# Transformer layer with gated delta-rule heads and windowed attention with sinks

A Trainium2 kernel in raw Bass, and a series of changes to it. Each change is traced through the code, then its result is given.

The kernel splits the transposed input and the weights into high and low parts, so that each `w_in` projection runs as three matmuls per contraction tile into one of two dense PSUM banks. Four delta-rule heads follow, each in four slots of 512 tokens; a slot turns k, q and v by transposes, inverts a triangular matrix in six levels and steps a state through four chunks, while the projections of the next slot fill gaps on the tensor engine. Four attention pairs then run on the same buffers, and a last loop projects, adds the residual and normalises. Each engine runs its own instruction stream, and hand-written semaphore counts, many of them computed by `Counter.at`, order producers and consumers. The decay rows take a detour: a transpose in `bank[5]` is copied to `g_turned`, stored to `g_rows` in DRAM, and loaded back broadcast over the partitions.

## The inputs

The reference program's inputs, by name, type and shape:

~~~text
x: float32 [1, 2048, 1024]
w_in: float32 [1, 1024, 3336]
conv_w: float32 [1, 4, 1536]
a_log: float32 [1, 4]
dt_bias: float32 [1, 4]
norm_w: float32 [1, 128]
sinks: float32 [1, 8]
w_out: float32 [1, 1024, 1024]
ln_g: float32 [1, 1024]
ln_b: float32 [1, 1024]
~~~

## The kernel

This version passes the check below. Parts that the changes do not touch are left out, as marked.

~~~python
import math
from contextlib import ExitStack
import numpy as np
import concourse.bass as bass
from concourse import mybir
F32 = mybir.dt.float32
F32R = mybir.dt.float32r
U8 = mybir.dt.uint8
ALU = mybir.AluOpType
ACT = mybir.ActivationFunctionType
P = 128
T = 2048
D = 1024
KT = D // P
AH = 4
CONV = 4
UNIT = 512
SBS = T // UNIT
CH = UNIT // P
NT = T // P
LEVELS = 6
PAIRS = 4
BD = 64
ALPHA = 2.0 ** 0.25
LN_EPS, RMS_EPS, L2_EPS = 1e-5, 1e-6, 1e-6
MASKED = -(2.0 ** 100)
EXP_LN_SET = "natural_log_exp_and_others"
N_CONST = 10
LOWEST = -3.0e38
COPY_AT = {4: [[0], [], [1], [2, 3]], 2: [[], [], [0], [1]], 0: [[]] * 4}
SPLIT_PARTS = ((0, 0), (0, 1), (1, 0))
LEVEL_FILL = [[(0, 2), (1, 2)], [(1, 4)], [(1, 4)], [(1, 5)], [(1, 5)], [(1, 4)],
              [(2, 4)], [(2, 4)], [(2, 4)], [(2, 4)], [(2, 4)], []]
RAW_COPY_AT = (0, 2, 5)
START_FILL = (6, 8, 5, 3)
STEP_FILL = [([(2, 4)], [(3, 3)], [(3, 1)])] + [([(3, 2)], [(3, 3)], [(3, 1)])] * (CH - 1)
END_FILL = 2
TURN_O_AFTER = 0
CONV_AT = [[], [(0, 0), (0, 1)], [(0, 2), (0, 3)], [(1, 0), (1, 1)], [(1, 2), (1, 3)], []]
V_CONV_AT = [(0, 1), (1, 2), (1, 2), (1, 0)]
class Counter:
    def __init__(self, sem, per, start=0):
        self.sem, self.per, self.start = sem, per, start
    def at(self, slot, k):
        h, sb = slot
        return h * (SBS * self.per) + (self.start + sb * self.per + k)
def n_keys(j, s, i):
    return P if s == 0 and i == 0 else 2 * P
def next_slot(slot):
    h, sb = slot
    return (h, sb + 1) if sb < SBS - 1 else (h + 1, 0)
def build_layer(nc, xT, x, w_in, w_ba, conv_w, a_log, dt_bias, norm_w, sinks, w_out, ln_g, ln_b,
                c_tri, c_ident, c_masks, c_dist, c_slope, y_spill, g_rows, out):
    ctx = ExitStack()
    with ctx:
        def sb(name, shape, dt=F32):
            return ctx.enter_context(nc.sbuf_tensor(name, shape, dt))
        def sem(name):
            return ctx.enter_context(nc.semaphore(name))
        def counter(name, per):
            return Counter(sem(name), per)
        from_one = []
        def sem_from_one(name):
            from_one.append(sem(name))
            return from_one[-1]
        def counter_from_one(name, per):
            return Counter(sem_from_one(name), per, start=1)
        bank = [ctx.enter_context(nc.psum_tensor(f"bank{i}", [P, 512], F32)) for i in range(8)]
        dense_bank = bank[0:2]
        half_bank = bank[2:4]
        turn_bank = bank[4:6]
        xr = sb("xr", [P, 2, KT, T], F32R)
        w = sb("w", [P, 4, 2, KT, P], F32R)
        w_raw = sb("w_raw", [P, 2, KT * P])
        ident = sb("ident", [P, P])
        tri = sb("tri", [P, P])
        eps = sb("eps", [P, 2])
        closed = sb("closed", [P, P])
        masks = sb("masks", [P, 1 + LEVELS, P], U8)
        first, levels = masks[:, 0], masks[:, 1:]
        ones = sb("ones", [P, P])
        convw_all = sb("convw_all", [P, AH + 1, 3, CONV])
        convw = sb("convw", [P, 3, CONV])
        normw = sb("normw", [P, 1])
# ... lines 85 to 88 left out
        G_, EG, BETA, NBETA, EKD, EGT = range(6)
# ... lines 90 to 92 left out
        conv_in = sb("conv_in", [P, 3, CONV - 1 + UNIT])
        kq = sb("kq", [P, 2, 2, UNIT])
        v_ch = sb("v_ch", [P, UNIT])
        z_raw = sb("z_raw", [P, UNIT])
# ... lines 97 to 125 left out
        v_tok = work[:, 4:8].rearrange("p a t n -> p (a t) n")
        q_in = [kq[:, i, 0] for i in range(2)]
        z_in = [kq[:, i, 1] for i in range(2)]
        score = conv_in[:].rearrange("p a n -> p (a n)")[:, 0:4 * 256].rearrange("p (r h n) -> p r h n", r=2, h=2)
        p_turned = [np_buf[:, i] for i in range(2)]
        bias = z_raw[:].rearrange("p (h n) -> p h n", h=2)
        dist = cols_all[:].rearrange("p h c t -> p (h c t)")[:, 0:2 * P]
        SLOPE, SINK, NSINK = range(3)
# ... lines 134 to 145 left out
        x_tile = [work[:, 4 + 2 * i:6 + 2 * i].rearrange("p a t n -> p (a t n)") for i in range(2)]
        res = [kq[:, i].rearrange("p a n -> p (a n)") for i in range(2)]
        gain = np_buf[:].rearrange("p a t n -> p (a t n)")
        shift = conv_in[:].rearrange("p a n -> p (a n)")[:, 0:D]
# ... lines 150 to 177 left out
        gate_ready = counter("gate_ready", 1)
        qtok_done = counter("qtok_done", 1)
        kk_done = counter("kk_done", 2)
        ktok_done = counter("ktok_done", 1)
# ... lines 182 to 203 left out
        g_turn_done = sem("g_turn_done")
        g_turned_ready = sem("g_turned_ready")
        g_stored = sem("g_stored")
        g_row_in = counter("g_row_in", 16)
# ... lines 208 to 264 left out
        def halves(buf):
            return [buf[:, 0:2], buf[:, 2:4]]
        def tiles(b, n=CH):
            return b[:, 0:n * P].rearrange("p (t n) -> p t n", n=P)
        def per_tile(col, n=CH):
            return col.unsqueeze(2).to_broadcast([P, n, P])
        def settle(engine):
            engine.sem_inc(passed[engine], 1)
        def dense(c, sbn, steps, place=None):
            place = c if place is None else place
            for s in steps:
                k, part = divmod(s, 3)
                wp, xp = SPLIT_PARTS[part]
                ins = nc.tensor.matmul(dense_bank[c % 2][:], w[:, place, wp, k, :],
                                       xr[:, xp, k, sbn * UNIT:(sbn + 1) * UNIT],
                                       start=(s == 0), stop=(s == 3 * KT - 1))
            return ins
        def count_b(unit, c):
            j, s = unit
            if type(j) is int and j == 0:
                return 64 + 4 * s + c + 1
            return j * 8 + (72 + 2 * s + c + 1)
        def next_tiles(j, s):
            nxt = next_slot((j, s))
            if type(j) is int and j == 0 and s < SBS - 1:
                return nxt, [(0, "k"), (1, "v"), (2, "q"), (3, "z")]
            if type(j) is int and j == PAIRS - 1 and s == SBS - 1:
                return nxt, []
            return nxt, [(0, "q"), (1, "z")]
        def attention_units(engine, program):
            for s in range(SBS):
                program(0, s)
            with engine.Fori(1, PAIRS - 1) as j:
                for s in range(SBS):
                    program(j, s)
            for s in range(SBS):
                program(PAIRS - 1, s)
        block = ctx.enter_context(nc.Block())
        @block.sync
        def _(sp):
            for one in from_one:
                sp.sem_inc(one, 1)
            def load_x(n):
                sbn, k2 = divmod(n, 4)
                if n >= 4:
                    sp.wait_ge(x_split, n - 3)
                sp.dma_start(x_stage[n % 4],
                             xT[2 * k2 * P:(2 * k2 + 2) * P, sbn * UNIT:(sbn + 1) * UNIT]
                             .rearrange("(k p) t -> p k t", p=P)).then_inc(x_in[n % 4], 16)
            def load_w(c, tile):
                sp.dma_start(w_raw[:, c % 2], tile).then_inc(w_landed[c % 2], 16)
# ... lines 316 to 324 left out
            for n in range(4, 16):
                load_x(n)
            sp.wait_ge(g_turned_ready, 1)
            sp.dma_start(g_rows[0:AH * NT], g_turned).then_inc(g_stored, 16)
            sp.dma_start(g_rows[AH * NT:(AH + 1) * NT], g_turned[0:NT]).then_inc(g_stored, 16)
            with sp.Fori(0, AH) as h:
                def load_next_w(c):
                    sp.wait_ge(w_ready, h * 4 + (4 + c - 1))
                    settle(sp)
                    load_w(c, w_in[bass.ds(h * 4 + (4 + c), 1)].rearrange("a p n -> (a p) n"))
                def store_y(s):
                    sp.wait_ge(y_out_ready.sem, y_out_ready.at((h, s), 1))
                    settle(sp)
                    sp.dma_start(y_spill[bass.ds(h, 1), :, s * UNIT:(s + 1) * UNIT].rearrange("a p n -> (a p) n"),
                                 y_out[:, s % 2]).then_inc(y_spilled[s % 2], 16)
# ... lines 340 to 349 left out
            def attention_unit(j, s):
                if s == 0 and not (type(j) is int and j == PAIRS - 1):
                    for c in range(2):
                        sp.wait_ge(w_ready, j * 2 + (19 + c))
                        settle(sp)
                        load_w(c, w_in[bass.ds(j * 2 + (20 + c), 1)].rearrange("a p n -> (a p) n"))
                if type(j) is int and j == PAIRS - 1:
                    for k in ((0, 1), (2, 3, 4, 5), (6, 7), ())[s]:
                        load_wo(k)
# ... lines 359 to 367 left out
            def load_wo(k):
                if k < 2:
                    sp.wait_ge(w_ready, 25 + k)
                else:
                    sp.wait_ge(wo_split, k - 1)
                sp.dma_start(w_raw[:, k % 2], w_out[k]).then_inc(w_landed[k % 2], 16)
            y_tiles = y_spill.rearrange("c p (t n) -> t p c n", n=P)
            def load_y_tile(t, i):
                sp.dma_start(y_tile[i], y_tiles[bass.ds(t, 1)].rearrange("a p c n -> (a p) c n")).then_inc(y_in[i], 16)
            def load_x_tile(t, i):
                sp.dma_start(x_tile[i], x[bass.ds(t * P, P)]).then_inc(xt_in[i], 16)
# ... lines 379 to 385 left out
            def store_tile(t2, i):
                t = t2 * 2 + i
                sp.wait_ge(shifted, t + 1)
                settle(sp)
                sp.dma_start(out[bass.ds(t * P, P)], res[i]).then_inc(out_sent[i], 16)
# ... lines 391 to 406 left out
        def _(pool):
            def split(c, landed, count):
                hi = w[:, c, 0].rearrange("p k n -> p (k n)")
                lo = w[:, c, 1].rearrange("p k n -> p (k n)")
                pool.wait_ge(w_landed[c % 2], landed)
                settle(pool)
                nc.gpsimd.tensor_scalar(hi, w_raw[:, c % 2], 1.0, None, ALU.mult).then_inc(w_high, 1)
                pool.wait_ge(w_high, count)
                nc.gpsimd.tensor_tensor(lo, w_raw[:, c % 2], hi, ALU.subtract).then_inc(w_ready, 1)
# ... lines 416 to 419 left out
            with pool.Fori(0, AH) as h:
                def clear_t(s):
                    pool.wait_ge(y_ready.sem, y_ready.at((h, s), 0))
                    settle(pool)
                    nc.gpsimd.tensor_copy(t_inv, ident[:].unsqueeze(1).to_broadcast([P, CH, P]))\
                        .then_inc(t_cleared.sem, 1)
                def split_next(c):
                    pool.wait_ge(dense_done.sem, dense_done.at((h, 3), c + 1))
                    split(c, h * 32 + 16 * (2 + c // 2 + 1), h * 4 + (4 + c + 1))
# ... lines 429 to 438 left out
                split(c, 16 * 11, 21 + c)
            with pool.Fori(1, PAIRS - 1) as j:
                for c in range(2):
                    pool.wait_ge(dense_done.sem, count_b((j, SBS - 1), c))
                    split(c, j * 16 + 16 * 11, j * 2 + (21 + c))
            for k in range(KT):
                pool.wait_ge(w_landed[k % 2], 16 * (14 + k // 2))
                pool.wait_ge(dense_done.sem, count_b((PAIRS - 1, k // 4), 1))
                raw = w_raw[:, k % 2].rearrange("p (a n) -> p a n", a=2)
                nc.gpsimd.tensor_scalar(wo_rows[k][:, 0], raw, 1.0, None, ALU.mult).then_inc(wo_high, 1)
                pool.wait_ge(wo_high, k + 1)
                nc.gpsimd.tensor_tensor(wo_rows[k][:, 1], raw, wo_rows[k][:, 0], ALU.subtract).then_inc(wo_split, 1)
            pool.wait_ge(gb_in, 32)
            with pool.Fori(0, NT // 2) as t2:
                for i in range(2):
                    pool.wait_ge(normed, t2 * 2 + (i + 1))
                    nc.gpsimd.tensor_tensor(res[i], res[i], gain, ALU.mult).then_inc(scaled, 1)
                    pool.wait_ge(scaled, t2 * 2 + (i + 1))
                    nc.gpsimd.tensor_tensor(res[i], res[i], shift, ALU.add).then_inc(shifted, 1)
        @block.tensor
        def _(pe):
            def project_first(c):
                pe.wait_ge(w_ready, c + 1)
                if c >= 2:
                    pe.wait_ge(raw_copied.sem, c - 1)
                for k2 in range(4):
                    pe.wait_ge(x_split, k2 + 1)
                    ins = dense(c, 0, range(6 * k2, 6 * k2 + 6))
                ins.then_inc(dense_done.sem, 1)
            project_first(0)
            project_first(1)
            pe.wait_ge(const_ready, 4)
            for sbn in range(SBS):
                pe.wait_ge(x_split, 4 * (sbn + 1))
                for n in range(24):
                    k, part = divmod(n, 3)
                    wp, xp = SPLIT_PARTS[part]
                    last = nc.tensor.matmul(bank[2 + sbn][0:2 * AH], ba_w[:, wp, k, :],
                                            xr[:, xp, k, sbn * UNIT:(sbn + 1) * UNIT], start=(n == 0), stop=(n == 23))
                last.then_inc(ba_projected, 1)
            project_first(2)
            for i in range(NT):
                pe.wait_ge(ba_copied, i // CH + 1)
                last = nc.tensor.transpose(bank[6][:, i * 8:(i + 1) * 8], ba_ch[:, i * P:(i + 1) * P],
                                           ident[0:2 * AH, 0:2 * AH])
            last.then_inc(ba_done, 1)
            project_first(3)
            pe.wait_ge(g_ready, 1)
            g_cols = pre[:, 5].rearrange("p h t -> p (h t)")
            nc.tensor.matmul(bank[3][:, 0:AH * NT], tri[:], g_cols, start=True, stop=True).then_inc(g_sums, 1)
            nc.tensor.matmul(bank[4][:, 0:AH * NT], ones[:], g_cols, start=True, stop=True).then_inc(g_sums, 1)
            pe.wait_ge(g_copied, 1)
            nc.tensor.transpose(bank[5][0:AH * NT, 0:P], pre[:, 2].rearrange("p h t -> p (h t)"), ident[:])\
                .then_inc(g_turn_done, 1)
            pe.wait_ge(g_turned_ready, 1)
            def turn_o(unit):
                pe.wait_ge(o_scaled_ready.sem, o_scaled_ready.at(unit, 1))
                for i in range(CH):
                    ins = nc.tensor.transpose(bank[6][:, i * P:(i + 1) * P], o_scaled[:, i], ident[:])
                ins.then_inc(ot_done.sem, 1)
            def slot_program(h, s):
                me = (h, s)
                nxt = next_slot(me)
                sbn = (s + 1) % SBS
                par = s % 2
                done = [0, 0, 0, 0]
                def fill(c, n):
                    a = done[c]
                    if a == 0:
                        if sbn == 0:
                            pe.wait_ge(w_ready, h * 4 + (4 + c + 1))
                        if c >= 2:
                            pe.wait_ge(raw_copied.sem, raw_copied.at(nxt, c - 1))
                        else:
                            pe.wait_ge(raw_copied.sem, raw_copied.at(me, c + 3))
                    ins = dense(c, sbn, range(a, a + n))
                    done[c] = a + n
                    if done[c] == 24:
                        ins.then_inc(dense_done.sem, 1)
                pe.wait_ge(prep_ready.sem, prep_ready.at(me, 1))
                if s > 0:
                    pe.wait_ge(o_ready.sem, o_ready.at(me, 0))
                    pe.wait_ge(state_ready.sem, state_ready.at(me, 0))
                for i in range(CH):
                    ins = nc.tensor.transpose(bank[5][:, i * P:(i + 1) * P], kq[:, par, 0, i * P:(i + 1) * P], ident[:])
                ins.then_inc(ktok_done.sem, 1)
                for i in range(CH):
                    ins = nc.tensor.transpose(bank[7][:, i * P:(i + 1) * P], kq[:, par, 1, i * P:(i + 1) * P], ident[:])
                ins.then_inc(qtok_done.sem, 1)
                for hf in range(2):
                    for i in range(2):
                        t = 2 * hf + i
                        ins = nc.tensor.matmul(half_bank[hf][:, i * 256:(i + 1) * 256],
                                               kq[:, par, 0, t * P:(t + 1) * P], kq[:, par, :, t * P:(t + 1) * P],
                                               start=True, stop=True)
                    ins.then_inc(kk_done.sem, 1)
                    if hf == TURN_O_AFTER and s > 0:
                        turn_o((h, s - 1))
                fill(0, START_FILL[0])
                pe.wait_ge(prep_ready.sem, prep_ready.at(me, 2))
                pe.wait_ge(y_out_ready.sem, y_out_ready.at(me, 0))
                for i in range(CH):
                    ins = nc.tensor.transpose(bank[6][:, i * P:(i + 1) * P], v_ch[:, i * P:(i + 1) * P], ident[:])
                ins.then_inc(vtok_done.sem, 1)
                fill(0, START_FILL[1])
                for hf in range(2):
                    pe.wait_ge(zp_ready.sem, zp_ready.at(me, 2 * hf + 2))
                    for i in range(2):
                        ins = nc.tensor.transpose(half_bank[hf][:, i * P:(i + 1) * P], p_buf[:, 2 * hf + i], ident[:])
                    ins.then_inc(zt_done.sem, 1)
                fill(0, START_FILL[2])
                for hf in range(2):
                    pe.wait_ge(t1_ready.sem, t1_ready.at(me, hf + 1))
                    for i in range(2):
                        ins = nc.tensor.transpose(half_bank[hf][:, i * P:(i + 1) * P], t_inv[:, 2 * hf + i], ident[:])
                    ins.then_inc(y1_done.sem, 1)
                fill(0, START_FILL[3])
                for l in range(LEVELS):
                    for hf in range(2):
                        if l == 0:
                            pe.wait_ge(y1_copied.sem, y1_copied.at(me, hf + 1))
                        else:
                            pe.wait_ge(y_ready.sem, y_ready.at(me, 2 * (l - 1) + hf + 1))
                        for i in range(2):
                            t = 2 * hf + i
                            ins = nc.tensor.matmul(half_bank[hf][:, i * P:(i + 1) * P], n_buf[:, t], y_inv[:, t],
                                                   start=True, stop=True)
                        ins.then_inc(p_done.sem, 1)
                        if l > 0:
                            if l == 1:
                                pe.wait_ge(k_dec_ready.sem, k_dec_ready.at(me, 1))
                            for i in range(2):
                                ins = nc.tensor.transpose(turn_bank[hf][:, i * P:(i + 1) * P],
                                                          y_inv[:, 2 * hf + i], ident[:])
                            ins.then_inc(turn_done.sem, 1)
                    for c, n in LEVEL_FILL[2 * l]:
                        fill(c, n)
                    for hf in range(2):
                        pe.wait_ge(p_copied.sem, p_copied.at(me, 2 * l + hf + 1))
                        if l > 0:
                            pe.wait_ge(t_copied.sem, t_copied.at(me, 2 * (l - 1) + hf + 1))
                        for i in range(2):
                            t = 2 * hf + i
                            ins = nc.tensor.matmul(half_bank[hf][:, i * P:(i + 1) * P], t_inv[:, t], p_buf[:, t],
                                                   start=True, stop=True)
                        ins.then_inc(yy_done.sem, 1)
                    for c, n in LEVEL_FILL[2 * l + 1]:
                        fill(c, n)
                for i in range(CH):
# ... lines 588 to 591 left out
                    pe.wait_ge(state_ready.sem, state_ready.at(me, i))
                    nc.tensor.matmul(bank[5][:, 0:P], kq[:, par, 0, i * P:(i + 1) * P], state[:],
                                     start=True, stop=True).then_inc(ks_done.sem, 1)
                    nc.tensor.matmul(bank[6][:, 0:P], kq[:, par, 1, i * P:(i + 1) * P], state[:],
                                     start=True, stop=True).then_inc(qs_done.sem, 1)
                    for c, n in STEP_FILL[i][0]:
# ... lines 598 to 600 left out
                    pe.wait_ge(resid_ready.sem, resid_ready.at(me, i + 1))
                    nc.tensor.matmul(bank[5][:, 0:P], y_inv[:, i], resid[:], start=True, stop=True)\
                        .then_inc(tr_done.sem, 1)
                    for c, n in STEP_FILL[i][1]:
                        fill(c, n)
                    pe.wait_ge(v_new_ready.sem, v_new_ready.at(me, i + 1))
                    nc.tensor.matmul(bank[5][:, 0:P], k_dec[:, i], v_new[:], start=True, stop=True)\
                        .then_inc(kv_done.sem, 1)
                    nc.tensor.matmul(bank[7][:, 0:P], pt[:, i], v_new[:], start=True, stop=True)\
                        .then_inc(o_done.sem, 1)
                    for c, n in STEP_FILL[i][2]:
# ... lines 612 to 619 left out
            def attention_unit(j, s):
# ... lines 621 to 625 left out
                def fill(n):
                    for _ in range(min(n, todo - done[0])):
                        c, step = divmod(done[0], 24)
                        if step == 0:
                            if sbn == 0:
                                pe.wait_ge(w_ready, j * 2 + (21 + c))
                            pe.wait_ge(raw_copied.sem, count_b(nxt, c) - 2)
                        ins = dense(c, sbn, [step], place=kinds[c][0])
                        done[0] += 1
                        if step == 23:
                            ins.then_inc(dense_done.sem, 1)
                first = type(j) is int and j == 0 and s == 0
                def scores(i):
                    qt = s * CH + i
                    k0 = max(qt - 1, 0) * P
                    n = (qt + 1) * P - k0
                    for hd in range(2):
                        rows = slice(hd * BD, (hd + 1) * BD)
                        if i >= 2:
                            pe.wait_ge(max_ready.sem, max_ready.at(me, 2 * (i - 2) + hd + 1))
                        nc.tensor.matmul(bank[2 + 2 * (i % 2) + hd][:, 0:n], q_in[s % 2][rows, i * P:(i + 1) * P],
                                         k_ch[rows, k0:k0 + n], start=True, stop=True).then_inc(score_done.sem, 1)
                def turn(i):
                    pe.wait_ge(p_scaled.sem, p_scaled.at(me, 2 * i + 2))
                    if i > 0:
                        pe.wait_ge(p_turned_ready.sem, p_turned_ready.at(me, i))
                    for hd in range(2):
                        for kb in range(1 if (s, i) == (0, 0) else 2):
                            q = 2 * hd + kb
                            ins = nc.tensor.transpose(bank[6][:, q * P:(q + 1) * P],
                                                      score[:, i % 2, hd, kb * P:(kb + 1) * P], ident[:])
                    ins.then_inc(p_turn_done.sem, 1)
                def values(i):
                    qt = s * CH + i
                    kbs = [0] if qt == 0 else [0, 1]
                    pe.wait_ge(p_turned_ready.sem, p_turned_ready.at(me, i + 1))
                    for hd in range(2):
                        for kb in kbs:
                            ins = nc.tensor.matmul(bank[7][hd * BD:(hd + 1) * BD, i * P:(i + 1) * P],
                                                   v_tok[:, max(qt - 1, 0) + kb, hd * BD:(hd + 1) * BD],
                                                   p_turned[i % 2][:, 2 * hd + kb],
                                                   start=(kb == kbs[0]), stop=(kb == kbs[-1]))
                    ins.then_inc(pv_done.sem, 1)
                if type(j) is int and j == 0 and s == 0:
                    pe.wait_ge(moved, 4)
                else:
                    pe.wait_ge(raw_copied.sem, count_b(me, 2 if (type(j) is int and j == 0) else 0))
                if not first:
                    pe.wait_ge(max_ready.sem, max_ready.at(me, 0))
                    pe.wait_ge(p_turned_ready.sem, p_turned_ready.at(me, 0))
                if type(j) is int and j == 0:
                    for i in range(CH):
                        ins = nc.tensor.transpose(bank[6][:, i * P:(i + 1) * P], v_ch[:, i * P:(i + 1) * P], ident[:])
                    ins.then_inc(vt_done.sem, 1)
                scores(0)
                scores(1)
                f = todo // 24 * 3
                fill(2 * f)
                if type(j) is int and j == 0:
                    pe.wait_ge(vt_copied.sem, s + 1)
                turn(0)
# ... lines 687 to 704 left out
            def project_tiles(t2, first):
                for i in range(2):
                    pe.wait_ge(y_low, t2 * 2 + (i + 1))
                    for half in range(2):
                        if not first:
                            pe.wait_ge(res_ready, t2 * 4 + (2 * i + half - 3))
                        for n in range(3 * KT):
                            k, part = divmod(n, 3)
                            wp, yp = SPLIT_PARTS[part]
                            ins = nc.tensor.matmul(bank[2 * i + half][:], y_split[i][:, yp, k],
                                                   wo_rows[k][:, wp, half],
                                                   start=(n == 0), stop=(n == 3 * KT - 1))
# ... lines 717 to 721 left out
        def _(act):
            for dst, src in ((ident[:], c_ident), (tri[:], c_tri), (ba_raw[:], w_ba), (masks_raw, c_masks),
                             (convw_all[:, 0:AH], conv_w), (normw[:], norm_w),
                             (dtb[:], dt_bias), (alog[:], a_log),
                             (pair_all[:, :, SLOPE], c_slope), (pair_all[:, :, SINK], sinks)):
                act.dma_start(dst, src).then_inc(const_in, 16)
            act.preload_act_table_set(EXP_LN_SET)
            def x_high_part(n):
                sbn, k2 = divmod(n, 4)
                act.wait_ge(x_in[n % 4], 16 * (n // 4 + 1))
                nc.scalar.activation(xr[:, 0, 2 * k2:2 * k2 + 2, sbn * UNIT:(sbn + 1) * UNIT], x_stage[n % 4], ACT.Copy)\
                    .then_inc(x_high, 1)
            def copy_raw(unit, c):
                act.wait_ge(dense_done.sem, dense_done.at(unit, c + 1))
                dst = conv_in[:, c, CONV - 1:] if c < 3 else z_raw[:]
                nc.scalar.activation(dst, dense_bank[c % 2][:], ACT.Copy).then_inc(raw_copied.sem, 1)
            for n in range(8):
                x_high_part(n)
            copy_raw((0, 0), 0)
            for n in range(8, 10):
                x_high_part(n)
            copy_raw((0, 0), 1)
            for n in range(10, 16):
                x_high_part(n)
            copy_raw((0, 0), 2)
            act.wait_ge(const_in, 16 * N_CONST)
            nc.scalar.activation(ea[:], alog[:], ACT.Exp).then_inc(pre_act, 1)
            act.wait_ge(pre_dve, 4)
            nc.scalar.activation(pre[:, 2], pre[:, 1], ACT.Exp, scale=-1.0).then_inc(pre_act, 1)
            nc.scalar.activation(pre[:, 3], pre[:, 6], ACT.Exp, scale=-1.0).then_inc(pre_act, 1)
            act.wait_ge(pre_act, 2)
            nc.scalar.activation(pre[:, 4], pre[:, 2], ACT.Ln, bias=1.0).then_inc(pre_act, 1)
            copy_raw((0, 0), 3)
            act.wait_ge(g_diff, 2)
            nc.scalar.activation(cols_all[:, :, EG], cols_all[:, :, G_], ACT.Exp).then_inc(pre_act, 1)
            nc.scalar.activation(cols_all[:, :, EKD], pre[:, 4], ACT.Exp).then_inc(pre_act, 1)
            nc.scalar.activation(cols_all[:, :, EGT], bank[4][:, 0:AH * NT].rearrange("p (h t) -> p h t", h=AH),
                                 ACT.Exp).then_inc(pre_act, 1)
            def prepare(unit, s):
                kq_s = kq[:, s % 2].rearrange("p a n -> p (a n)")
                act.wait_ge(conv_ready.sem, conv_ready.at(unit, 2))
                nc.scalar.activation(kq_s, kq_s, ACT.Silu).then_inc(prep_ready.sem, 1)
                act.wait_ge(conv_ready.sem, conv_ready.at(unit, 3))
                nc.scalar.activation(v_ch[:], v_ch[:], ACT.Silu).then_inc(prep_ready.sem, 1)
            def load_g_row(unit, row):
                rows = g_rows[bass.ds(row, CH)].rearrange("t n -> (t n)")
                act.dma_start(decay.rearrange("p t n -> p (t n)"), rows.partition_broadcast(P)).then_inc(g_row_in.sem, 16)
            prepare((0, 0), 0)
            act.wait_ge(g_stored, 32)
            load_g_row((0, 0), 0)
            def slot_program(h, s):
                me = (h, s)
                nxt = next_slot(me)
                if s == 0:
                    act.preload_act_table_set(EXP_LN_SET)
                def squares(a, turned, src, dst):
                    act.wait_ge(turned.sem, turned.at(me, 1))
                    for i in range(CH):
                        nc.scalar.activation(dst[:, i], src[:, i * P:(i + 1) * P], ACT.Square,
                                             accum_out=sums_sq[:, a, i:i + 1]).then_inc(kq_ss_ready.sem, 1)
                squares(0, ktok_done, bank[5], n_buf)
                act.wait_ge(kq_ss_ready.sem, kq_ss_ready.at(me, CH))
                nc.scalar.activation(ln_ss[:, 0], sums_sq[:, 0], ACT.Ln, bias=eps[:, 0:1]).then_inc(ln_ready.sem, 1)
                act.wait_ge(ln_ready.sem, ln_ready.at(me, 1))
                nc.scalar.activation(r_k[:], ln_ss[:, 0], ACT.Exp, scale=-0.5).then_inc(rk_ready.sem, 1)
                squares(1, qtok_done, bank[7], p_buf)
                act.wait_ge(gdiff_ready.sem, gdiff_ready.at(me, CH))
                nc.scalar.activation(decay, decay, ACT.Exp).then_inc(decay_ready.sem, 1)
                act.wait_ge(kq_ss_ready.sem, kq_ss_ready.at(me, 2 * CH))
                nc.scalar.activation(ln_ss[:, 1], sums_sq[:, 1], ACT.Ln, bias=eps[:, 0:1]).then_inc(ln_ready.sem, 1)
                act.wait_ge(ln_ready.sem, ln_ready.at(me, 2))
                nc.scalar.activation(rq2[:], ln_ss[:, 1], ACT.Exp, scale=-1.0).then_inc(rk_ready.sem, 1)
                for hf in range(2):
                    act.wait_ge(y1_done.sem, y1_done.at(me, hf + 1))
                    nc.scalar.activation(halves(y_inv)[hf], tiles(half_bank[hf], 2), ACT.Copy)\
                        .then_inc(y1_copied.sem, 1)
                act.wait_ge(zp_ready.sem, zp_ready.at(me, 4))
                load_g_row(nxt, h * NT + (s + 1) * CH)
                for l in range(LEVELS):
                    for hf in range(2):
                        act.wait_ge(p_done.sem, p_done.at(me, 2 * l + hf + 1))
                        nc.scalar.activation(halves(p_buf)[hf], tiles(half_bank[hf], 2), ACT.Copy)\
                            .then_inc(p_copied.sem, 1)
                        if l > 0:
                            act.wait_ge(turn_done.sem, turn_done.at(me, 2 * (l - 1) + hf + 1))
                            nc.scalar.activation(halves(t_inv)[hf], tiles(turn_bank[hf], 2), ACT.Copy)\
                                .then_inc(t_copied.sem, 1)
                    if l in RAW_COPY_AT:
                        c = RAW_COPY_AT.index(l)
                        act.wait_ge(tail_saved.sem, tail_saved.at(me, c + 1))
                        copy_raw(nxt, c)
                act.wait_ge(y_out_ready.sem, y_out_ready.at(me, 0))
                act.wait_ge(raw_copied.sem, raw_copied.at(me, 4))
                nc.scalar.activation(gate[:], z_raw[:], ACT.Silu).then_inc(gate_ready.sem, 1)
                act.wait_ge(y_ready.sem, y_ready.at(me, 2 * LEVELS))
                prepare(nxt, s + 1)
                act.preload_act_table_set(EXP_LN_SET)
                act.wait_ge(small.sem, small.at(me, 5))
                nc.scalar.activation(rms_ln[:], rms_in[:], ACT.Ln, bias=eps[:, 0:1]).then_inc(rms_ln_ready.sem, 1)
                act.wait_ge(small.sem, small.at(me, 6))
                nc.scalar.activation(o_scale[:], rms_sum[:], ACT.Exp, scale=-0.5).then_inc(o_scale_ready.sem, 1)
                copy_raw(nxt, 3)
# ... lines 824 to 835 left out
            def attention_unit(j, s):
# ... lines 837 to 839 left out
                def copy_next(c):
                    act.wait_ge(dense_done.sem, count_b(nxt, c))
                    kind = kinds[c][1]
                    if kind == "v":
                        act.wait_ge(vt_done.sem, s + 1)
                    dst = {"k": k_ch[:, sn * UNIT:(sn + 1) * UNIT], "v": v_ch[:], "q": q_in[sn % 2], "z": z_in[sn % 2]}[kind]
                    nc.scalar.activation(dst, dense_bank[c % 2][:], ACT.Copy).then_inc(raw_copied.sem, 1)
                for i in range(CH):
# ... lines 848 to 855 left out
                    if i == CH - 1:
                        if type(j) is int and j == 0 and s == 0:
                            act.wait_ge(moved, 4)
                        else:
                            act.wait_ge(raw_copied.sem, count_b(me, 3 if (type(j) is int and j == 0) else 1))
                            act.wait_ge(y_b_ready.sem, y_b_ready.at(me, 0))
                        nc.scalar.activation(gate[:], z_in[s % 2], ACT.Silu).then_inc(gate_b_ready.sem, 1)
# ... lines 863 to 866 left out
            def high(t2, i):
                act.wait_ge(y_in[i], t2 * 16 + 16)
                nc.scalar.activation(y_split[i][:, 0], y_tile[i], ACT.Copy).then_inc(y_high, 1)
            def inverse_deviation(t2, i):
                act.wait_ge(moments_ready, t2 * 2 + (i + 1))
                nc.scalar.activation(ln_var[:], moments[:, 1:2], ACT.Ln, bias=eps[:, 1:2]).then_inc(var_ready, 1)
                act.wait_ge(var_ready, t2 * 2 + (i + 1))
                nc.scalar.activation(rstd[:], ln_var[:], ACT.Exp, scale=-0.5).then_inc(rstd_ready, 1)
# ... lines 875 to 885 left out
        def _(dve):
            def x_low_part(n):
                sbn, k2 = divmod(n, 4)
                at = (slice(2 * k2, 2 * k2 + 2), slice(sbn * UNIT, (sbn + 1) * UNIT))
                dve.wait_ge(x_high, n + 1)
                nc.vector.tensor_tensor(xr[:, 1, at[0], at[1]], x_stage[n % 4], xr[:, 0, at[0], at[1]], ALU.subtract)\
                    .then_inc(x_split, 1)
# ... lines 893 to 911 left out
            def conv(unit, s, c, step, part=(0, UNIT), piece=None):
                last = CONV - 1 if piece is None else 2 * CONV - 1
                piece = step if piece is None else piece
                acc = (kq[:, s % 2, 1], kq[:, s % 2, 0], v_ch)[c][:, part[0]:part[1]]
                tap = conv_in[:, c, step + part[0]:step + part[1]]
                if piece == 0:
# ... lines 918 to 932 left out
            def conv_v(unit, s, piece):
                step, half = divmod(piece, 2)
                conv(unit, s, 2, step, (half * UNIT // 2, (half + 1) * UNIT // 2), piece)
# ... lines 936 to 974 left out
            dve.wait_ge(g_turn_done, 1)
            nc.vector.tensor_copy(g_turned, bank[5][0:AH * NT, 0:P]).then_inc(g_turned_ready, 1)
            dve.wait_ge(masks_ready, 1)
            dve.wait_ge(pre_act, 7)
            dve.wait_ge(pre_dve, 8)
            def gated(unit, s):
                h = unit[0]
                dve.wait_ge(ot_done.sem, ot_done.at(unit, 1))
                dve.wait_ge(gate_ready.sem, gate_ready.at(unit, 1))
                dve.wait_ge(y_spilled[s % 2], h * 32 + (16 * (s // 2) + 1))
                nc.vector.scalar_tensor_tensor(y_out[:, s % 2], bank[6][:], normw[:], gate[:], ALU.mult, ALU.mult)\
                    .then_inc(y_out_ready.sem, 1)
# ... lines 987 to 990 left out
                def next_conv(c, step):
                    conv(nxt, (s + 1) % SBS, c, step)
                v_pieces = iter(range(2 * CONV))
                def next_v_pieces(n):
                    for _ in range(n):
                        conv_v(nxt, (s + 1) % SBS, next(v_pieces))
# ... lines 997 to 1092 left out
            def attention_unit(j, s):
                me = (j, s)
                if s == 0:
# ... lines 1096 to 1101 left out
                    dve.wait_ge(bias_ready, j * 2 + 2)
                if type(j) is int and j == 0:
                    dve.wait_ge(vt_done.sem, s + 1)
                    nc.vector.tensor_copy(v_tok[:, s * CH:(s + 1) * CH], tiles(bank[6])).then_inc(vt_copied.sem, 1)
# ... lines 1106 to 1122 left out
                def normalise_scores(i):
                    n = n_keys(j, s, i)
                    dve.wait_ge(exp_ready.sem, exp_ready.at(me, 2 * i + 2))
                    dve.wait_ge(sink_exp_ready.sem, sink_exp_ready.at(me, i + 1))
                    nc.vector.tensor_tensor(denom[:, i], row_sum[:, i], sink_exp[:, i], ALU.add).then_inc(denom_step.sem, 1)
                    dve.wait_ge(denom_step.sem, denom_step.at(me, 2 * i + 1))
                    nc.vector.reciprocal(denom_inv[:, i], denom[:, i]).then_inc(denom_step.sem, 1)
                    dve.wait_ge(denom_step.sem, denom_step.at(me, 2 * i + 2))
                    for hd in range(2):
                        p = score[:, i % 2, hd, 0:n]
                        nc.vector.tensor_scalar(p, p, denom_inv[:, i, hd:hd + 1], None, ALU.mult).then_inc(p_scaled.sem, 1)
                def copy_turned(i):
                    blocks = 1 if n_keys(j, s, i) == P else 2
                    view = lambda a: a.rearrange("p (h k) n -> p h k n", k=2)[:, :, 0:blocks]
                    dve.wait_ge(p_turn_done.sem, p_turn_done.at(me, i + 1))
                    if i >= 2:
                        dve.wait_ge(pv_done.sem, pv_done.at(me, i - 1))
                    nc.vector.tensor_copy(view(p_turned[i % 2]), view(tiles(bank[6]))).then_inc(p_turned_ready.sem, 1)
# ... lines 1141 to 1159 left out
            def low(t2, i):
                dve.wait_ge(y_high, t2 * 2 + (i + 1))
                nc.vector.tensor_tensor(y_split[i][:, 1], y_tile[i], y_split[i][:, 0], ALU.subtract).then_inc(y_low, 1)
# ... lines 1163 to 1187 left out
ORDER = ["xT", "x", "w_in", "w_ba", "conv_w", "a_log", "dt_bias", "norm_w", "sinks", "w_out", "ln_g", "ln_b",
# ... lines 1189 to 1229 left out
def kernel(**inputs):
# ... lines 1231 to 1234 left out
    args = [nc.dram_tensor(n, arrays[n].shape, mybir.dt.from_np(arrays[n].dtype), kind="ExternalInput").ap()
            for n in ORDER]
    y_spill = nc.dram_tensor("y_spill", (KT, P, T), F32, kind="Internal").ap()
    out = nc.dram_tensor("out", (T, D), F32, kind="ExternalOutput").ap()
    g_rows = nc.dram_tensor("g_rows", ((AH + 1) * NT, P), F32, kind="Internal").ap()
# ... lines 1240 to 1243 left out
~~~

## The check

Each version is built for the chip and then run in the instruction-level simulator with its race detector on. The run must end, and the outputs must be finite and agree with the reference within bounds. A version can fail by a data race (a PSUM bank conflict among them), a semaphore race, a deadlock, NaN or inf, wrong values, a read of memory that it has not written, or a refusal by the build. The simulator fills memory that was never written with NaN and refuses most reads of bytes that still belong to an earlier tile.

## Change 1, to the kernel above

~~~diff
--- before.py
+++ after.py
@@ -35,7 +35,6 @@
 START_FILL = (6, 8, 5, 3)
 STEP_FILL = [([(2, 4)], [(3, 3)], [(3, 1)])] + [([(3, 2)], [(3, 3)], [(3, 1)])] * (CH - 1)
 END_FILL = 2
-TURN_O_AFTER = 0
 CONV_AT = [[], [(0, 0), (0, 1)], [(0, 2), (0, 3)], [(1, 0), (1, 1)], [(1, 2), (1, 3)], []]
 V_CONV_AT = [(0, 1), (1, 2), (1, 2), (1, 0)]
 class Counter:
@@ -490,7 +489,6 @@
             pe.wait_ge(g_copied, 1)
             nc.tensor.transpose(bank[5][0:AH * NT, 0:P], pre[:, 2].rearrange("p h t -> p (h t)"), ident[:])\
                 .then_inc(g_turn_done, 1)
-            pe.wait_ge(g_turned_ready, 1)
             def turn_o(unit):
                 pe.wait_ge(o_scaled_ready.sem, o_scaled_ready.at(unit, 1))
                 for i in range(CH):
@@ -532,7 +530,7 @@
                                                kq[:, par, 0, t * P:(t + 1) * P], kq[:, par, :, t * P:(t + 1) * P],
                                                start=True, stop=True)
                     ins.then_inc(kk_done.sem, 1)
-                    if hf == TURN_O_AFTER and s > 0:
+                    if hf == 0 and s > 0:
                         turn_o((h, s - 1))
                 fill(0, START_FILL[0])
                 pe.wait_ge(prep_ready.sem, prep_ready.at(me, 2))
@@ -766,9 +764,9 @@
             def load_g_row(unit, row):
                 rows = g_rows[bass.ds(row, CH)].rearrange("t n -> (t n)")
                 act.dma_start(decay.rearrange("p t n -> p (t n)"), rows.partition_broadcast(P)).then_inc(g_row_in.sem, 16)
-            prepare((0, 0), 0)
             act.wait_ge(g_stored, 32)
             load_g_row((0, 0), 0)
+            prepare((0, 0), 0)
             def slot_program(h, s):
                 me = (h, s)
                 nxt = next_slot(me)
~~~

The change writes `TURN_O_AFTER` as a literal 0, drops the tensor engine's wait on `g_turned_ready`, and puts `prepare((0, 0), 0)` after the `g_stored` wait and `load_g_row`. Two things are to be checked: whether the copy into `g_turned` finishes reading `bank[5]` before the first `ktok_done` transposes write it, and whether `g_stored` reaches 32 without needing anything that `prepare` signals.

The prologue transpose that signals `g_turn_done` writes `bank[5][0:AH * NT, 0:P]`, 64 partitions. The vector engine's copy into `g_turned` reads them and raises `g_turned_ready` to 1 on completion. The sync engine waits for that 1 before it issues the two `g_rows` DMAs. The activation engine now passes `act.wait_ge(g_stored, 32)` ahead of `prepare((0, 0), 0)`, whose first Silu raises `prep_ready`. In slot (0, 0) the tensor engine waits for `prep_ready.at(me, 1)` before the k transposes write `bank[5]`. Three semaphores in a row carry the end of the read to that write.

`g_stored` receives 2 × 16 = 32 from the two DMAs. Behind them stand `g_turned_ready` and then `g_turn_done`, which the tensor engine signals in its prologue. `prepare` signals `prep_ready`, and the tensor engine awaits it in `slot_program`, behind that prologue. The four `project_first` calls bring `dense_done` to 4, so `copy_raw((0, 0), 3)` is served as well. The count of 32 closes no circle, and the literal `hf == 0` equals the old constant.

Verdict: it passes the check.

Result: the version passed the check.

## Change 2, on top of change 1

~~~diff
--- before.py
+++ after.py
@@ -35,6 +35,7 @@
 START_FILL = (6, 8, 5, 3)
 STEP_FILL = [([(2, 4)], [(3, 3)], [(3, 1)])] + [([(3, 2)], [(3, 3)], [(3, 1)])] * (CH - 1)
 END_FILL = 2
+TURN_O_AFTER = 1
 CONV_AT = [[], [(0, 0), (0, 1)], [(0, 2), (0, 3)], [(1, 0), (1, 1)], [(1, 2), (1, 3)], []]
 V_CONV_AT = [(0, 1), (1, 2), (1, 2), (1, 0)]
 class Counter:
@@ -481,7 +482,6 @@
                 last = nc.tensor.transpose(bank[6][:, i * 8:(i + 1) * 8], ba_ch[:, i * P:(i + 1) * P],
                                            ident[0:2 * AH, 0:2 * AH])
             last.then_inc(ba_done, 1)
-            project_first(3)
             pe.wait_ge(g_ready, 1)
             g_cols = pre[:, 5].rearrange("p h t -> p (h t)")
             nc.tensor.matmul(bank[3][:, 0:AH * NT], tri[:], g_cols, start=True, stop=True).then_inc(g_sums, 1)
@@ -518,11 +518,11 @@
                     pe.wait_ge(o_ready.sem, o_ready.at(me, 0))
                     pe.wait_ge(state_ready.sem, state_ready.at(me, 0))
                 for i in range(CH):
+                    ins = nc.tensor.transpose(bank[7][:, i * P:(i + 1) * P], kq[:, par, 1, i * P:(i + 1) * P], ident[:])
+                ins.then_inc(qtok_done.sem, 1)
+                for i in range(CH):
                     ins = nc.tensor.transpose(bank[5][:, i * P:(i + 1) * P], kq[:, par, 0, i * P:(i + 1) * P], ident[:])
                 ins.then_inc(ktok_done.sem, 1)
-                for i in range(CH):
-                    ins = nc.tensor.transpose(bank[7][:, i * P:(i + 1) * P], kq[:, par, 1, i * P:(i + 1) * P], ident[:])
-                ins.then_inc(qtok_done.sem, 1)
                 for hf in range(2):
                     for i in range(2):
                         t = 2 * hf + i
@@ -530,7 +530,7 @@
                                                kq[:, par, 0, t * P:(t + 1) * P], kq[:, par, :, t * P:(t + 1) * P],
                                                start=True, stop=True)
                     ins.then_inc(kk_done.sem, 1)
-                    if hf == 0 and s > 0:
+                    if hf == TURN_O_AFTER and s > 0:
                         turn_o((h, s - 1))
                 fill(0, START_FILL[0])
                 pe.wait_ge(prep_ready.sem, prep_ready.at(me, 2))
@@ -764,9 +764,9 @@
             def load_g_row(unit, row):
                 rows = g_rows[bass.ds(row, CH)].rearrange("t n -> (t n)")
                 act.dma_start(decay.rearrange("p t n -> p (t n)"), rows.partition_broadcast(P)).then_inc(g_row_in.sem, 16)
+            prepare((0, 0), 0)
             act.wait_ge(g_stored, 32)
             load_g_row((0, 0), 0)
-            prepare((0, 0), 0)
             def slot_program(h, s):
                 me = (h, s)
                 nxt = next_slot(me)
~~~

The change removes `project_first(3)`, transposes q before k, moves `turn_o` behind the second `kk_done` half, and returns `prepare((0, 0), 0)` to before `load_g_row`. Two things are to be checked: whether `dense_done` reaches the count that `copy_raw((0, 0), 3)` awaits, and whether the first k transposes into `bank[5]` follow the copy that reads it into `g_turned`.

`copy_raw((0, 0), 3)` waits for `dense_done.at(unit, c + 1)`, which is 4 for slot (0, 0). Each `project_first` call adds one, and the calls for 0, 1 and 2 leave the count at 3. The next increment belongs to `fill` in the tensor engine's `slot_program`, and ahead of it stands `pe.wait_ge(prep_ready.sem, prep_ready.at(me, 1))`. `prep_ready` is raised by `prepare((0, 0), 0)`, which the activation engine issues after that `copy_raw`.

The circle is closed: activation holds with 3 of 4, and the tensor engine, which owes the fourth, holds for `prep_ready`. The vector engine stops at `dve.wait_ge(pre_act, 7)`, because the three exponentials that would bring `pre_act` from 4 to 7 are queued behind the blocked copy.

`bank[5]` holds a second fault. With `prepare` ahead of the `g_stored` wait, `prep_ready` no longer carries the end of the `g_turned` copy, and putting q first into `bank[7]` adds no wait. The deadlock is met first, since both groups of transposes lie behind the `prep_ready` wait that never passes.

Verdict: it deadlocks.

Result: the version deadlocked.

~~~text
DeadlockException: Deadlock detected!
simulate(): machine quiescent with 44 timeline(s) still parked — deadlock:
  core 0 I-127: parked on SemWait { wait: SyncWait { sync_type: semaphore, id: 179, ant_name: Some("y_out_ready"), wait_mode: sem_ge_reg, wait_value: None, wait_reg: Some("SP_tmp_124") }, receive_overhead_ns: 0 }
  core 0 I-4018: parked on SemWait { wait: SyncWait { sync_type: semaphore, id: 124, ant_name: Some("dense_done"), wait_mode: sem_ge_imm, wait_value: Some(4), wait_reg: None }, receive_overhead_ns: 8 }
  core 0 I-4020: parked on DeviceAcquire { device: Engine { engine: Activation, component: WAIT_STAGE }, role: OTHER, parts: DeviceParts { mask: 65535, mode: 0 } }
  core 0 I-4021: parked on DeviceAcquire { device: Engine { engine: Activation, component: WAIT_STAGE }, role: OTHER, parts: DeviceParts { mask: 65535, mode: 0 } }
[cut]
~~~

## Change 3, to the kernel above

~~~diff
--- before.py
+++ after.py
@@ -35,7 +35,7 @@
 START_FILL = (6, 8, 5, 3)
 STEP_FILL = [([(2, 4)], [(3, 3)], [(3, 1)])] + [([(3, 2)], [(3, 3)], [(3, 1)])] * (CH - 1)
 END_FILL = 2
-TURN_O_AFTER = 0
+TURN_O_AFTER = 1
 CONV_AT = [[], [(0, 0), (0, 1)], [(0, 2), (0, 3)], [(1, 0), (1, 1)], [(1, 2), (1, 3)], []]
 V_CONV_AT = [(0, 1), (1, 2), (1, 2), (1, 0)]
 class Counter:
~~~

The change sets `TURN_O_AFTER` to 1, so that the previous slot's `turn_o` is issued after the second half of the `kk_done` matmuls instead of the first. Two things are to be checked: whether `ot_done` is still signalled before the tensor engine waits on the `y_out_ready` count that `gated` supplies, and whether `bank[6]` is free of pending reads when `turn_o` writes it.

In a slot with `s > 0` the tensor engine issues both `kk_done` halves, then `turn_o((h, s - 1))` at `hf` = 1, then the six steps of `fill(0, START_FILL[0])`, and only then the wait on `y_out_ready.at(me, 0)`. `gated` supplies that count after `ot_done.at(unit, 1)`, which `turn_o`'s fourth transpose signals. The signal stands ahead of the wait in one queue, so the count can arrive.

The last product in `bank[6]` from the preceding slot is the `qs_done` matmul of step 3. It is the state's share of the output, which ends in `o_scaled`. The tensor engine passes `o_ready.at(me, 0)` at the slot's head and `o_scaled_ready.at(unit, 1)` inside `turn_o`, both before the first transpose there. The pair that now goes first writes `half_bank[1]`, which is `bank[3]`, so `bank[6]` gains no new reader.

That pair has moved ahead of the `o_scaled_ready` wait. It stays behind `state_ready.at(me, 0)`, and the state of step 3 was made through `y_inv[:, 3]`, which took the last level's product out of `bank[3]`.

Verdict: it passes the check.

Result: the version passed the check.

## Change 4, on top of change 1

~~~diff
--- before.py
+++ after.py
@@ -35,6 +35,7 @@
 START_FILL = (6, 8, 5, 3)
 STEP_FILL = [([(2, 4)], [(3, 3)], [(3, 1)])] + [([(3, 2)], [(3, 3)], [(3, 1)])] * (CH - 1)
 END_FILL = 2
+TURN_O_AFTER = 1
 CONV_AT = [[], [(0, 0), (0, 1)], [(0, 2), (0, 3)], [(1, 0), (1, 1)], [(1, 2), (1, 3)], []]
 V_CONV_AT = [(0, 1), (1, 2), (1, 2), (1, 0)]
 class Counter:
@@ -489,6 +490,7 @@
             pe.wait_ge(g_copied, 1)
             nc.tensor.transpose(bank[5][0:AH * NT, 0:P], pre[:, 2].rearrange("p h t -> p (h t)"), ident[:])\
                 .then_inc(g_turn_done, 1)
+            pe.wait_ge(g_turned_ready, 1)
             def turn_o(unit):
                 pe.wait_ge(o_scaled_ready.sem, o_scaled_ready.at(unit, 1))
                 for i in range(CH):
@@ -764,9 +766,9 @@
             def load_g_row(unit, row):
                 rows = g_rows[bass.ds(row, CH)].rearrange("t n -> (t n)")
                 act.dma_start(decay.rearrange("p t n -> p (t n)"), rows.partition_broadcast(P)).then_inc(g_row_in.sem, 16)
+            prepare((0, 0), 0)
             act.wait_ge(g_stored, 32)
             load_g_row((0, 0), 0)
-            prepare((0, 0), 0)
             def slot_program(h, s):
                 me = (h, s)
                 nxt = next_slot(me)
~~~

The change adds the constant `TURN_O_AFTER = 1`, has the tensor engine wait on `g_turned_ready`, and puts `prepare((0, 0), 0)` before the `g_stored` wait and `load_g_row`. Two things are to be checked: whether `turn_o`, under the printed test `hf == 0`, precedes the `v_ch` transposes into `bank[6]`, and whether the `g_turned` copy finishes reading `bank[5]` before the first k transposes.

The test in `slot_program` of the version it starts from reads `if hf == 0 and s > 0`, so the new constant does not steer it. `turn_o((h, s - 1))` puts four transposes into `bank[6]` and signals `ot_done`. Behind it in the same queue come the second `kk_done` half into `bank[3]`, six steps of `fill`, the wait on `prep_ready.at(me, 2)` and the wait on `y_out_ready.at(me, 0)`; then the `v_ch` transposes write `bank[6]`. `gated` waits for `ot_done.at(unit, 1)`, reads `bank[6]` and raises `y_out_ready` on completion, so that read is over before the overwrite.

The copy into `g_turned` raises `g_turned_ready` to 1 when it has read `bank[5]`. The tensor engine waits for that 1 directly after the transpose that signals `g_turn_done`, the copy's own wait, and `slot_program` with the k transposes lies behind it. With `prepare((0, 0), 0)` first, `prep_ready` no longer carries this order and need not. The sync engine's two DMAs still give `g_stored` 2 × 16 = 32, so `load_g_row((0, 0), 0)` is released.

Verdict: it passes the check.

Result: the version passed the check.
